# Layer-norm statistics schedule at the end of the retention phase: order of centring, squares, mean and mean subtraction across the engines

A Trainium2 kernel in raw Bass, reviewed for correctness before it was run.

## The reference

~~~python
import math
import jax, jax.numpy as jnp
from jax import lax
import numpy as np
D_MODEL = 2048
BATCH = 1
SEQ = 256
DEPTH = 2
DEC_BATCH = 8
DEC_SEQ = 8
PAST_LEN = 2048
PAGE_SIZE = 128
N_MIXERS = 2
N_RET_LAYERS = (DEPTH + 1) // 2
N_CONV_LAYERS = DEPTH // 2
N_META = 16
RET_HEADS = 8
RET_DK = D_MODEL // RET_HEADS
RET_DV = 2 * RET_DK
RET_QK = RET_HEADS * RET_DK
RET_V = RET_HEADS * RET_DV
CHUNK = 128
CONV_WIDTH = 3
CONV_E = D_MODEL
ROPE_BASE = 10000.0
LN_EPS = 1e-5
GN_EPS = 1e-6
DEEPNORM_ALPHA = (2.0 * DEPTH) ** 0.25
DEEPNORM_BETA = (8.0 * DEPTH) ** -0.25
kernel_name = "retnet_shortconv_hybrid_step"
def _decay_log():
    return jnp.log1p(-jnp.exp2(-5.0 - jnp.arange(RET_HEADS, dtype=jnp.float32)))
def layer_norm(x, g, b):
    xf = x.astype(jnp.float32)
    mu = jnp.mean(xf, axis=-1, keepdims=True)
    var = jnp.mean(jnp.square(xf - mu), axis=-1, keepdims=True)
    y = (xf - mu) * lax.rsqrt(var + LN_EPS)
    return (y * g.astype(jnp.float32) + b.astype(jnp.float32)).astype(x.dtype)
def rotary(t, pos):
    half = t.shape[-1] // 2
    freqs = ROPE_BASE ** (-jnp.arange(half, dtype=jnp.float32) * 2.0 / t.shape[-1])
    ang = pos.astype(jnp.float32)[:, None] * freqs[None, :]
    cos = jnp.cos(ang).astype(t.dtype)
    sin = jnp.sin(ang).astype(t.dtype)
    t1, t2 = t[..., :half], t[..., half:]
    return jnp.concatenate([t1 * cos - t2 * sin, t1 * sin + t2 * cos], axis=-1)
def retention_chunk(q, k, v, S):
    dt = q.dtype
    L = q.shape[2]
    lg = _decay_log()
    idx = jnp.arange(L, dtype=jnp.float32)
    diff = idx[:, None] - idx[None, :]
    dmask = jnp.exp(jnp.where(diff[None] >= 0, diff[None] * lg[:, None, None], -jnp.inf)).astype(dt)
    q_decay = jnp.exp((idx + 1.0)[None, :] * lg[:, None]).astype(dt)
    k_decay = jnp.exp((L - 1.0 - idx)[None, :] * lg[:, None]).astype(dt)
    s_decay = jnp.exp(L * lg).astype(dt)
    scores = jnp.einsum('bhld,bhmd->bhlm', q, k) * dmask
    out = (jnp.einsum('bhlm,bhmv->bhlv', scores, v)
           + jnp.einsum('bhld,bhdv->bhlv', q, S) * q_decay[:, :, None])
    S_new = S * s_decay[:, None, None] + jnp.einsum('bhmd,bhmv->bhdv', k * k_decay[:, :, None], v)
    return out, S_new
def retention_prompt(q, k, v):
    B = q.shape[0]
    S0 = jnp.zeros((B, RET_HEADS, RET_DK, RET_DV), q.dtype)
    out_meta, S = retention_chunk(q[:, :, :N_META], k[:, :, :N_META], v[:, :, :N_META], S0)
    def to_chunks(t):
        t = t[:, :, N_META:]
        b, h, l, d = t.shape
        return t.reshape(b, h, l // CHUNK, CHUNK, d).transpose(2, 0, 1, 3, 4)
    def step(S, qkv):
        qc, kc, vc = qkv
        o, S = retention_chunk(qc, kc, vc, S)
        return S, o
    S, outs = lax.scan(step, S, (to_chunks(q), to_chunks(k), to_chunks(v)))
    outs = outs.transpose(1, 2, 0, 3, 4).reshape(B, RET_HEADS, -1, RET_DV)
    return jnp.concatenate([out_meta, outs], axis=2), S
def retention_layer(h, pos, w_in, w_out, state):
    B, L, _ = h.shape
    proj = h @ w_in
    q, k, v, g = jnp.split(proj, [RET_QK, 2 * RET_QK, 2 * RET_QK + RET_V], axis=-1)
    q = q.reshape(B, L, RET_HEADS, RET_DK).transpose(0, 2, 1, 3)
    k = k.reshape(B, L, RET_HEADS, RET_DK).transpose(0, 2, 1, 3)
    v = v.reshape(B, L, RET_HEADS, RET_DV).transpose(0, 2, 1, 3)
    q = rotary(q, pos) * jnp.asarray(RET_DK ** -0.5, q.dtype)
    k = rotary(k, pos)
    if state is None:
        y, S_new = retention_prompt(q, k, v)
    else:
        y, S_new = retention_chunk(q, k, v, state.astype(q.dtype))
    yf = y.astype(jnp.float32)
    mu = jnp.mean(yf, axis=-1, keepdims=True)
    var = jnp.mean(jnp.square(yf - mu), axis=-1, keepdims=True)
    yn = ((yf - mu) * lax.rsqrt(var + GN_EPS)).astype(h.dtype)
    yn = yn.transpose(0, 2, 1, 3).reshape(B, L, RET_V)
    return (jax.nn.silu(g) * yn) @ w_out, S_new
def conv_layer(h, w_in, conv_w, w_out, state):
    L = h.shape[1]
    proj = h @ w_in
    b_gate, c_gate, v, z = jnp.split(proj, 4, axis=-1)
    u = c_gate * v
    if state is None:
        up = jnp.pad(u, ((0, 0), (CONV_WIDTH - 1, 0), (0, 0)))
    else:
        up = jnp.concatenate([state.astype(u.dtype), u], axis=1)
    conv = sum(conv_w[j] * up[:, j:j + L] for j in range(CONV_WIDTH))
    new_state = up[:, -(CONV_WIDTH - 1):]
    return (jax.nn.silu(z) * b_gate * conv) @ w_out, new_state
def setup_inputs(seed: int = 0) -> dict:
    key = jax.random.key(seed)
    ks = jax.random.split(key, 13)
    f32 = jnp.float32
    x_prompt = jax.random.normal(ks[0], (BATCH, SEQ, D_MODEL), f32)
    x_sample = jax.random.normal(ks[1], (DEC_BATCH, DEC_SEQ, D_MODEL), f32)
    gam = 1.0 - np.exp2(-5.0 - np.arange(RET_HEADS, dtype=np.float32))
    s_scale = jnp.asarray((1.0 / (1.0 - gam)) ** 0.5, f32)[None, None, :, None, None]
    state_ret = jax.random.normal(ks[2], (N_RET_LAYERS, DEC_BATCH, RET_HEADS, RET_DK, RET_DV), f32) * s_scale
    state_conv = jax.random.normal(ks[3], (N_CONV_LAYERS, DEC_BATCH, CONV_WIDTH - 1, CONV_E), f32)
    meta = jax.random.normal(ks[4], (N_META, D_MODEL), f32)
    w_ret_in = jax.random.normal(ks[5], (N_RET_LAYERS, D_MODEL, 2 * RET_QK + 2 * RET_V), f32) * D_MODEL ** -0.5
    w_ret_out = (jax.random.normal(ks[6], (N_RET_LAYERS, RET_V, D_MODEL), f32)
                 * (2.0 / (RET_V + D_MODEL)) ** 0.5 * DEEPNORM_BETA)
    w_conv_in = jax.random.normal(ks[7], (N_CONV_LAYERS, D_MODEL, 4 * CONV_E), f32) * D_MODEL ** -0.5
    conv_w = jax.random.normal(ks[8], (N_CONV_LAYERS, CONV_WIDTH, CONV_E), f32) * CONV_WIDTH ** -0.5
    w_conv_out = (jax.random.normal(ks[9], (N_CONV_LAYERS, CONV_E, D_MODEL), f32)
                  * (2.0 / (CONV_E + D_MODEL)) ** 0.5 * DEEPNORM_BETA)
    ln_g = 1.0 + 0.02 * jax.random.normal(ks[10], (DEPTH, D_MODEL), f32)
    ln_b = 0.02 * jax.random.normal(ks[11], (DEPTH, D_MODEL), f32)
    return {"x_prompt": x_prompt, "x_sample": x_sample, "state_ret": state_ret, "state_conv": state_conv,
            "meta": meta, "w_ret_in": w_ret_in, "w_ret_out": w_ret_out, "w_conv_in": w_conv_in,
            "conv_w": conv_w, "w_conv_out": w_conv_out, "ln_g": ln_g, "ln_b": ln_b}
def reference(x_prompt, x_sample, state_ret, state_conv, meta, w_ret_in, w_ret_out,
              w_conv_in, conv_w, w_conv_out, ln_g, ln_b):
    B = x_prompt.shape[0]
    xp = jnp.concatenate(
        [jnp.broadcast_to(meta[None].astype(x_prompt.dtype), (B, N_META, D_MODEL)), x_prompt], axis=1)
    xs = x_sample
    pos_p = jnp.arange(N_META + x_prompt.shape[1], dtype=jnp.int32)
    pos_s = PAST_LEN + jnp.arange(x_sample.shape[1], dtype=jnp.int32)
    alpha = jnp.asarray(DEEPNORM_ALPHA, xp.dtype)
    ret_p, ret_s, conv_p, conv_s = [], [], [], []
    for i in range(DEPTH):
        j = i // N_MIXERS
        if i % N_MIXERS == 0:
            mp, sp = retention_layer(xp, pos_p, w_ret_in[j], w_ret_out[j], None)
            ms, ss = retention_layer(xs, pos_s, w_ret_in[j], w_ret_out[j], state_ret[j])
            ret_p.append(sp)
            ret_s.append(ss)
        else:
            mp, sp = conv_layer(xp, w_conv_in[j], conv_w[j], w_conv_out[j], None)
            ms, ss = conv_layer(xs, w_conv_in[j], conv_w[j], w_conv_out[j], state_conv[j])
            conv_p.append(sp)
            conv_s.append(ss)
        xp = layer_norm(alpha * xp + mp, ln_g[i], ln_b[i])
        xs = layer_norm(alpha * xs + ms, ln_g[i], ln_b[i])
    y_prompt = xp[:, N_META:]
    y_sample = xs
    return (y_prompt, y_sample, jnp.stack(ret_p), jnp.stack(ret_s), jnp.stack(conv_p), jnp.stack(conv_s))
_drawn_inputs = setup_inputs
def setup_inputs(seed=0):
    import zlib
    import numpy as np
    out = dict(_drawn_inputs(seed))
    spreads = {}
    factors = {}
    for name, (base, spread) in spreads.items():
        noise = np.random.default_rng([zlib.crc32(name.encode()), seed]).standard_normal(out[name].shape)
        drawn = base * np.exp(spread * noise) if base else spread * noise
        out[name] = __import__('jax').numpy.asarray(drawn.astype(out[name].dtype))
    for name, factor in factors.items():
        out[name] = (out[name] * factor).astype(out[name].dtype)
    return out
~~~

## The kernel before

This version passed the check below.

Parts that the change does not touch are left out, as marked.

~~~python
from contextlib import ExitStack
import numpy as np
import concourse.bass as bass
from concourse import mybir
F32 = mybir.dt.float32
F32R = mybir.dt.float32r
ALU = mybir.AluOpType
ACT = mybir.ActivationFunctionType
P = 128
D = 2048
KT = D // P
SEQ, META, NB, DSEQ, PAST = 256, 16, 8, 8, 2048
NSAMP = NB * DSEQ
PROMPT = META + SEQ
T = PROMPT + NSAMP
WIDTH = 3
CUT = META - (WIDTH - 1)
N = T - CUT
NOUT = N - (WIDTH - 1)
NP_ = PROMPT - CUT
HEADS, DK, DV = 8, 256, 512
DKB, DVB = DK // P, DV // P
ALPHA = float(np.float32(4.0 ** 0.25))
LN_EPS, GN_EPS = 1e-5, 1e-6
KEY = [(0, 128), (128, 128), (256, 80)]
QRY = [(0, 128 - CUT), (128 - CUT, 128), (256 - CUT, 80)]
SC = [(0, NP_), (128 - CUT, NP_ - (128 - CUT)), (256 - CUT, 80)]
A_AT = [0, NP_ + NSAMP, NP_ + NSAMP + SC[1][1] + NSAMP]
A_LEN = A_AT[2] + 80
M_AT = [0, SC[0][1], SC[0][1] + SC[1][1]]
QD_AT = M_AT[2] + SC[2][1]
KD_AT = QD_AT + NSAMP
TAB = KD_AT + T
HALF = 1024
CPH = 32
RAW = 4
SPL = 2
NE = KT
CPE = 8
HEAD_CH = HEADS * CPH
CONV_CH = NE * CPE
OUT_CH = KT * 2
ROWS_U = 10
FIRST = 4
SUMS = KT - 2
SQS = (6, KT - 2)
TURN = 3
LESS = (KT, 13)
QS_AT = {5: (0,), 6: (1,), 7: (2,), 10: (3, 4), 11: (5,), 12: (6, 7), 13: (8,), 14: (9, 10), 15: (11,),
         16: (12, 13), 17: (14,), 18: (15,)}
KV_AT = {19: 0, 20: 1, 21: 2, 22: 3, 24: 4, 25: 5, 26: 6, 27: 7, 29: 8, 30: 9, 32: 10, 33: 11, 34: 12, 36: 13, 37: 14,
         39: 15}
KB_AT = {18: 0, 20: 1, 22: 2, 24: 3, 27: 4, 30: 5, 33: 6, 36: 7}
EARLY = (4, 9)
XC = 8
KV_NEXT = min(t for i, t in KV_AT.items() if i >= CPH) // 2
SA_AT = {5: 0, 7: 1, 12: 2, 14: 3, 16: 4, 17: 5, 18: 6, 20: 7}
def due(table, i, first=False, last=False):
    own = [(0, table[i])] if i in table and not last else []
    return own + ([(1, table[i + CPH])] if i + CPH in table and not first else [])
# ... lines 61 to 65 left out
def hybrid_step(nc, x_t, w_head, w_conv, w_cout, s_in, tables, trig, consts, lnp, cw, cs_in,
                y_t, s_prompt, s_out, cs_out):
    ctx = ExitStack()
    with ctx:
        def sb(name, shape, dt=F32):
            return ctx.enter_context(nc.sbuf_tensor(name, [P] + shape, dt))
        def count(name, per=1, credit=0):
            return Count(ctx.enter_context(nc.semaphore(name)), per, credit)
# ... lines 74 to 80 left out
        bank_p = [ctx.enter_context(nc.psum_tensor(f"proj{i}", [P, 512], F32)) for i in range(2)]
        bank_q = ctx.enter_context(nc.psum_tensor("qs", [P, 512], F32))
        bank_r = [ctx.enter_context(nc.psum_tensor(f"side{i}", [P, 512], F32)) for i in range(5)]
# ... lines 84 to 92 left out
        def rb(name, shape, dt=F32):
            return ret.enter_context(nc.sbuf_tensor(name, [P] + shape, dt))
# ... lines 95 to 198 left out
        def square_used(n, k):
            return (n_qs[n].sem, n_qs[n].at(0, k + 1)) if k < SQS[n] else (n_qp[n].sem, k + 1 - SQS[n])
        def blk(k, n=0):
            c = slice(META if n else CUT, T)
            return acc[:, k, c] if isinstance(k, int) else acc[:, bass.ds(k, 1), c].rearrange("p a n -> p (a n)")
        def cols(ap, n):
            return ap[:, 2 * n:N]
        def conv_done(j, i):
# ... lines 207 to 252 left out
        def _(pool):
# ... lines 254 to 264 left out
            def store(h, b, back=0):
                pool.wait_ge(s_new.sem, s_new.at(h, 2 * b + 2, back))
                pool.sem_inc(passed.sem, 1)
                pool.dma_start(s_out[b, h - back], sb_[:, b % 4, :, :]).then_inc(sb_out[b % 4].sem, 16)
            def reload(h, b, back=0):
                pool.wait_ge(sb_out[b % 4].sem, sb_out[b % 4].at(h, 16 * (b // 4 + 1), back))
                pool.sem_inc(passed.sem, 1)
                nxt = s_in[b + 4, h - back] if b < NB - 4 else s_in[b + 4 - NB, h + 1 - back]
                pool.dma_start(sb_[:, b % 4, :, :], nxt).then_inc(sb_in[b % 4].sem, 16)
            def norm_zero(n):
                sem, v = sums_read(n, 0)
                pool.wait_ge(sem, v)
                pool.memset(ln_s4[:, :], 0.0)
                pool.memset(ln_qs[:, :], 0.0).then_inc(n_zero[n].sem, 1)
                pool.wait_ge(n_zero[n].sem, 1)
                pool.sem_inc(n_qs[n].sem, n_qs[n].credit)
            def add_sum(n, k):
                sem, v = sums_read(n, k)
                pool.wait_ge(sem, v)
                if k:
                    pool.wait_ge(n_su[n].sem, k)
                src, dst = cols(ln_s4 if k <= FIRST else ln_su, n), cols(ln_s4 if k < FIRST else ln_su, n)
                pool.tensor_tensor(dst, src, blk(k, n), ALU.add).then_inc(n_su[n].sem, 1)
            def add_square(n, slot, made, before):
                pool.wait_ge(n_sq[n].sem, made)
                pool.wait_ge(n_qs[n].sem, before)
                s = cols(ln_qs, n)
                pool.tensor_tensor(s, s, cols(ln_x[:, slot], n), ALU.add).then_inc(n_qs[n].sem, 1)
            def less_mean(n):
                pool.wait_ge(n_m[n].sem, 1)
                pool.wait_ge(n_x[n].sem, KT)
                for k in range(LESS[n]):
                    pool.tensor_tensor(blk(k, n), blk(k, n), cols(ln_m, n), ALU.subtract).then_inc(n_t[n].sem, 1)
            def head(h, first, last):
                if not first:
                    for b in range(KV_NEXT, NB):
                        store(h, b, 1)
                        reload(h, b - 1, 1)
                pool.wait_ge(y_ve.sem, y_ve.at(h))
                pool.tensor_tensor(rstd[:, :], gvar[:, :], mhalf[:, :], ALU.pow).then_inc(y_rs.sem, 1)
                if not last:
                    pool.wait_ge(a_f.sem, a_f.at(h, 3))
                    pool.sem_inc(passed.sem, 1)
                    pool.dma_start(tab[:, :], tables[h + 1, :, 0:TAB]).then_inc(tab_in.sem, 16)
                for b in range(KV_NEXT):
                    if b == 2:
                        pool.wait_ge(st_read.sem, st_read.at(h, 2))
                        pool.sem_inc(passed.sem, 1)
                        pool.dma_start(s_prompt[h], pst[:, :, :]).then_inc(st_out.sem, 16)
                    if b == 4:
                        pool.wait_ge(st_out.sem, h * 16 + 16)
                        pool.sem_inc(st_free.sem, 1)
                    if not last or b != 4:
                        store(h, b)
                    if last:
                        if b == 1:
                            norm_zero(0)
                        for k in {1: (0, 1), 2: (2, 3, 4, 5), 3: (6, 7, 8, 9, 10, 11), 4: (12, 13)}.get(b, ()):
                            add_sum(0, k)
                            if k in (9, 11):
                                for q in range(3 * (k // 2) - 12, 3 * (k // 2) - 9):
                                    add_square(0, q % TURN, q + 1, n_qs[0].at(0, q))
                    if last and b == 4:
                        store(h, b)
                    if b:
                        reload(h, b - 1)
                    elif not first:
                        reload(h, NB - 1, 1)
            head(0, True, False)
# ... lines 334 to 344 left out
            with pool.Fori(3, OUT_CH // 4 - 1) as j:
                for i in range(TURN):
                    add_square(1, i, n_sq[1].at(j, i - 5, 1), n_qs[1].at(j, i - 6, 1))
                for e in range(2):
                    pool.wait_ge(o_read.sem, o_read.at(j, e + 1))
                    pool.wait_ge(n_su[1].sem, 2 * j + e)
                    s = cols(ln_su, 1)
                    pool.tensor_tensor(s, s, blk(2 * j + e, 1), ALU.add).then_inc(n_su[1].sem, 1)
            for q in range(12, SQS[1]):
                add_square(1, q % TURN, q + 1, n_qs[1].at(0, q))
            less_mean(1)
# ... lines 356 to 361 left out
        def _(act):
            def round_chunk(base, r, per, i):
# ... lines 364 to 367 left out
                act.wait_ge(w_l.sem, r * per + (base + i + 1 - SPL + RAW))
                act.copy(w_hi[:, i % SPL, :], w_raw[:, i % RAW, :]).then_inc(w_h.sem, 1)
            act.sem_inc(st_read.sem, st_read.credit)
            act.wait_ge(touch_set.sem, 1)
            for c in range(XC):
                cs = slice(c * KT // XC, (c + 1) * KT // XC)
                act.wait_ge(x_in[c].sem, 16)
                act.copy(xh[:, cs, :], acc[:, cs, :]).then_inc(x_h.sem, 1)
                if c in (1, 5):
                    round_chunk(0, 0, CPH, c // 4)
# ... lines 378 to 384 left out
            def first_mean(n):
                act.wait_ge(n_first[n].sem, 1)
                act.activation(cols(ln_c, n), bank_q[:, 2 * n:N], ACT.Copy, scale=float(KT // FIRST)).then_inc(n_c[n].sem, 1)
            def square(n, slot, made):
                act.wait_ge(n_x[n].sem, made)
                x = cols(ln_x[:, slot], n)
                act.activation(x, x, ACT.Square).then_inc(n_sq[n].sem, 1)
            def head(h, first, last=False):
                act.activation(gate_touch[:, :], gate_touch[:, :], ACT.Silu).then_inc(gate_set.sem, 1)
                def s_round(t):
# ... lines 395 to 397 left out
                    act.wait_ge(s_q.sem, s_q.at(h, t - 1))
                    act.copy(s_hi[:, t % 2, :], sa[:, b % 2, t % 2, :]).then_inc(s_h.sem, 1)
                def z_round(*js):
                    for j in js:
                        act.wait_ge(z_f.sem, z_f.at(h, j + 1))
                        act.copy(z_hi[:, j, :], tmp[:, j % 2, 0:N]).then_inc(z_h.sem, 1)
                def side(i):
                    if first and i == 2:
                        act.wait_ge(con_in.sem, 16)
                        act.copy(fold[:, :], fold_raw).then_inc(fold_set.sem, 1)
                    if i == 4:
                        act.wait_ge(q_rot.sem, q_rot.at(h, 2))
                        act.copy(q_hi, q_raw).then_inc(q_h.sem, 1)
                        act.wait_ge(qs_t.sem, qs_t.at(h))
                        act.copy(qz_rows[:, :, :, 0:8],
                                 tmp[:, 0, 0:DKB * NSAMP].rearrange("p (d b r) -> p d b r", d=DKB, b=NB)
                                 ).then_inc(qz_h.sem, 1)
                    if i == 8:
                        act.wait_ge(k_rot.sem, k_rot.at(h, 2))
                        act.copy(kt_hi, k_raw).then_inc(k_h.sem, 1)
                    if i == 9:
                        act.wait_ge(k_d.sem, k_d.at(h))
                        for d in range(DKB):
                            src = k_dec[:, d, PROMPT:].rearrange("p (f n) -> p f n", f=2)
                            act.copy(st_k[:, d, :, 0, :], src)
                            act.copy(st_k[:, d, :, 1, :], src).then_inc(sk_h.sem, 1)
                    if 10 <= i <= 16 and i % 2 == 0:
                        g = 4 + (i - 10) // 2
                        act.wait_ge(w_lu.sem, w_lu.at(h, 2 * g + 2))
                        act.copy(v_t[:, g - 4, :], bank_p[g % 2][:, 0:T]).then_inc(p_act.sem, 1)
                    if i == 12:
                        for m in range(3):
                            rows = KEY[m][1]
                            src = (bank_r[3][0:rows, 256 * m:256 * m + 256] if m < 2 else bank_r[4][0:rows, 0:256])
                            act.wait_ge(kt_done.sem, kt_done.at(h, m + 1))
                            if m < 2:
                                act.copy(k_hi[0:rows, m, :], src).then_inc(kn_h.sem, 1)
                            else:
                                act.activation(k_hi[0:rows, m, :], src, ACT.Copy,
                                               scale=row_mask[0:rows, :]).then_inc(kn_h.sem, 1)
                    if i == 12:
                        act.wait_ge(ks_done.sem, ks_done.at(h))
                        act.copy(k_st[:, :, :], bank_r[0][:, :].rearrange("p (f n) -> p f n", f=2)).then_inc(ks_made.sem, 1)
                    if i in (13, 14):
                        for m in ((0, 1), (2,))[i - 13]:
# ... lines 443 to 445 left out
                            rows = KEY[m][1]
                            act.copy(a_hi[0:rows, A_AT[m]:A_AT[m] + n], at[0:rows]).then_inc(a_h.sem, 1)
                    if i == 16:
                        act.wait_ge(p_act.sem, p_act.at(h, 4))
                        for d in range(DVB):
                            src = v_t[:, d, PROMPT:].rearrange("p (f n) -> p f n", f=2)
                            act.copy(st_v[:, d, :, 0, :], src)
                            act.copy(st_v[:, d, :, 2, :], src).then_inc(sv_h.sem, 1)
                    if i == 17:
                        for m in range(3):
                            rows = KEY[m][1]
                            act.wait_ge(vt_done.sem, vt_done.at(h, m + 1))
                            act.copy(v_hi[0:rows, m, :], bank_r[m][0:rows, :]).then_inc(vn_h.sem, 1)
                    if i == 18:
                        for f in range(2):
                            act.wait_ge(vs_done.sem, vs_done.at(h, f + 1))
                            act.copy(v_st[:, f, :], bank_r[3 + f][:, :]).then_inc(vs_made.sem, 1)
                    if 18 <= i <= 24 and i % 2 == 0:
                        g = 8 + (i - 18) // 2
                        act.wait_ge(w_lu.sem, w_lu.at(h, 2 * g + 2))
                        act.activation(gate[:, g - 8, :], bank_p[g % 2][:, 0:N], ACT.Silu).then_inc(p_act.sem, 1)
                    if i == 19:
                        act.wait_ge(s_q.sem, s_q.at(h, 2 * NB))
                        act.copy(y_f[:, 0, :], bank_q[:, :]).then_inc(yf_h.sem, 1)
                    if i == 24:
                        z_round(3)
                    if i in (23, 24):
                        d = i - 23
                        act.wait_ge(st_done.sem, st_done.at(h, d + 1))
                        act.copy(pst[:, d, :], bank_q[:, :]).then_inc(st_read.sem, 1)
                    if i == 23:
                        z_round(0, 1, 2)
                    for back, b in due(KB_AT, i, first):
                        kb_make(h, b, back)
                for i in range(CPH):
                    if i > 1 and i - 1 not in EARLY or i == 1 and not first:
                        round_chunk(0, h, CPH, i)
                    if i in EARLY:
                        round_chunk(0, h, CPH, i + 1)
                    side(i)
                    for t in QS_AT.get(i, ()):
                        s_round(t)
                    if last and i == 29:
                        first_mean(0)
                    if last and i >= 30:
                        for k in range(TURN * (i - 30), TURN * (i - 29)):
                            square(0, k % TURN, k + 1)
                round_chunk(0, h, CPH, CPH)
            head(0, True)
            with act.Fori(1, HEADS - 1) as h:
                head(h, False)
            head(HEADS - 1, False, True)
            def norm(n, first):
                act.activation(gate_touch[:, :], gate_touch[:, :], ACT.Sqrt).then_inc(gate_set.sem, 1)
                for k in range(first, KT):
                    if n == 0 and k == 9:
                        round_chunk(HEAD_CH, 0, CPE, 1)
                    square(n, k % TURN, k + 1)
                    if k == (11, KT - 1)[n]:
                        act.wait_ge(n_mean[n].sem, 1)
                        act.copy(cols(ln_m, n), bank_r[0][:, 2 * n:N]).then_inc(n_m[n].sem, 1)
                act.wait_ge(n_f[n].sem, 3)
                act.activation(cols(ln_v[:, 1], n), cols(ln_v[:, 0], n), ACT.Sqrt).then_inc(n_sd[n].sem, 1)
            def add_bias(n, k):
                act.activation(blk(k, n), blk(k, n), ACT.Identity, bias=lnt[:, 1, n, k:k + 1]).then_inc(n_o[n].sem, 1)
            norm(0, 6)
            act.wait_ge(ln_in.sem, 16)
            for k in range(KT):
                act.wait_ge(n_s[0].sem, k + 1)
                act.activation(xh[:, k, CUT:T], blk(k), ACT.Identity, bias=lnt[:, 1, 0, k:k + 1]).then_inc(n_h[0].sem, 1)
                if k in (10, 14):
                    round_chunk(HEAD_CH, 0, CPE, k // 4)
            def conv_hi(j):
                act.wait_ge(c_m.sem, c_m.at(j))
                act.copy(m_hi[:, bass.ds(j, 1), :].rearrange("p a n -> p (a n)"), m_f[:, :]).then_inc(c_mh.sem, 1)
            def conv(j, done):
                act.activation(gate_touch[:, :], gate_touch[:, :], ACT.Silu).then_inc(gate_set.sem, 1)
                for i in range(CPE):
                    if i > done:
                        round_chunk(HEAD_CH, j, CPE, i)
                    if done:
                        for back, b in due(KB_AT, i, last=True):
                            kb_make(HEADS, b, back)
                    if done and i >= 4:
                        for k in range(4 * i - 16, 4 * i - 12):
                            act.wait_ge(n_l[0].sem, k + 1)
                            add_bias(0, k)
                    if i == 3:
                        act.wait_ge(w_lu.sem, conv_done(j, 2))
                        act.copy(c_sb[:, :], bank_p[0][:, 0:N]).then_inc(c_c.sem, 1)
                    if i == 6:
                        act.wait_ge(w_lu.sem, conv_done(j, 5))
# ... lines 538 to 543 left out
            def out_chunks(j):
                for i in range(1, 4 if isinstance(j, int) and j == OUT_CH // 4 - 1 else 5):
                    round_chunk(HEAD_CH + CONV_CH, j, 4, i)
                    if i == 2 and isinstance(j, int) and j == 2:
                        first_mean(1)
                    if i == 1 and not isinstance(j, int):
                        for q in range(TURN):
                            square(1, q, n_x[1].at(j, q - 5, 1))
            for j in range(3):
                out_chunks(j)
# ... lines 554 to 561 left out
        def _(dve):
            f = lambda ap: ap.bitcast(F32)
            TT = dve.tensor_tensor
# ... lines 565 to 588 left out
            def kv_update(h, t, back):
                b, bank = t // 2, bank_r[3 + t % 2]
                if t % 2 == 0:
                    dve.wait_ge(sb_in[b % 4].sem, sb_in[b % 4].at(h, 16 * (b // 4 + 1), back))
# ... lines 593 to 596 left out
            def centre(n, k, slot, free):
                if free is not None:
                    dve.wait_ge(*free)
                dve.wait_ge(n_c[n].sem, 1)
                TT(cols(ln_x[:, slot], n), blk(k, n), cols(ln_c, n), ALU.subtract).then_inc(n_x[n].sem, 1)
            def centre_blocks(n, ks):
                for k in ks:
                    dve.wait_ge(*sums_read(n, k))
                    centre(n, k, k % TURN, square_used(n, k - TURN) if k >= TURN else None)
            def head(h, first, last=False):
# ... lines 607 to 633 left out
                def side(i):
# ... lines 635 to 670 left out
                    if i == 12:
                        for m in range(3):
                            rows = KEY[m][1]
                            src = (bank_r[3][0:rows, 256 * m:256 * m + 256] if m < 2 else bank_r[4][0:rows, 0:256])
                            dve.wait_ge(kn_h.sem, kn_h.at(h, max(m + 1, 2)))
                            o, hi = k_lo[0:rows, m, :], f(k_hi[0:rows, m, :])
# ... lines 677 to 681 left out
                    if i in (13, 14):
                        ms = ((0, 1), (2,))[i - 13]
                        for m in ms:
                            rows, n, bank = KEY[m][1], SC[m][1], bank_r[(1, 2, 0)[m]]
                            dve.wait_ge(sc_done.sem, sc_done.at(h, m + 1))
                            if m >= 2:
# ... lines 688 to 702 left out
                    if i == 17:
                        for m in range(3):
                            rows = KEY[m][1]
                            dve.wait_ge(vn_h.sem, vn_h.at(h, m + 1))
                            TT(v_lo[0:rows, m, :], bank_r[m][0:rows, :], f(v_hi[0:rows, m, :]), ALU.subtract).then_inc(vn_l.sem, 1)
                    if i == 19:
                        dve.wait_ge(s_new.sem, s_new.at(h, 0))
# ... lines 710 to 712 left out
                    if i in (19, 20):
                        for t in ((0, 1), (2,))[i - 19]:
                            rows = QRY[t][1]
                            dve.wait_ge(y_done.sem, y_done.at(h, t + 1))
                            dve.bn_stats(stat[0:rows, t, :], bank_r[t][0:rows, :]).then_inc(y_st.sem, 1)
                            dve.wait_ge(y_st.sem, y_st.at(h, t + 1))
                            dve.sem_inc(passed.sem, 1)
# ... lines 720 to 723 left out
                    if i == 21:
                        dve.wait_ge(y_rs.sem, y_rs.at(h))
                        for t in range(3):
                            rows = QRY[t][1]
                            dve.tensor_scalar(y_n[0:rows, t, :], bank_r[t][0:rows, :], mv[0:rows, t, 0:1],
                                              rstd[0:rows, t:t + 1], ALU.subtract, ALU.mult).then_inc(y_nm.sem, 1)
                    if i in (23, 24):
                        for j in range(3) if i == 23 else (3,):
                            dve.wait_ge(yt_done.sem, yt_done.at(h, j + 1))
                            dve.wait_ge(p_act.sem, p_act.at(h, 5 + j))
                            if j >= 2:
                                dve.wait_ge(z_l.sem, z_l.at(h, j - 1))
                            TT(tmp[:, j % 2, 0:N], bank_r[j % 3][:, 0:N], gate[:, j, :], ALU.mult).then_inc(z_f.sem, 1)
                            dve.wait_ge(z_h.sem, z_h.at(h, j + 1))
                            TT(z_lo[:, j, :], tmp[:, j % 2, 0:N], f(z_hi[:, j, :]), ALU.subtract).then_inc(z_l.sem, 1)
                    if i >= 25:
                        out_read(i - 25)
                    for back, t in due(KV_AT, i - 1, first):
                        kv_update(h, t, back)
                for i in range(CPH):
                    if i == 24:
                        side(i)
                        rest_chunk(0, h, CPH, i)
                    else:
                        if i > 1 or i == 1 and not first:
                            rest_chunk(0, h, CPH, i)
                        side(i)
                    for t in QS_AT.get(i, ()):
                        s_rest(t)
                    if last and i >= 29:
                        centre_blocks(0, range(TURN * (i - 29), TURN * (i - 28)))
                if not last:
                    rest_chunk(0, h, CPH, CPH)
                out_read(7)
            head(0, True)
            with dve.Fori(1, HEADS - 1) as h:
                head(h, False)
            head(HEADS - 1, False, True)
            def norm(n):
                centre_blocks(n, range(9, KT) if n == 0 else (KT - 1,))
                if n == 0:
                    for i in range(2):
                        rest_chunk(HEAD_CH, 0, CPE, i)
                v = [cols(ln_v[:, i], n) for i in range(3)]
                dve.wait_ge(n_m[n].sem, 1)
                TT(v[1], cols(ln_m, n), cols(ln_c, n), ALU.subtract).then_inc(n_f[n].sem, 1)
                dve.wait_ge(n_f[n].sem, 1)
                TT(v[0], v[1], v[1], ALU.mult).then_inc(n_f[n].sem, 1)
                dve.wait_ge(n_f[n].sem, 2)
                dve.wait_ge(n_qp[n].sem, KT - SQS[n])
                dve.scalar_tensor_tensor(v[0], bank_r[1][:, 2 * n:N], LN_EPS, v[0], add, ALU.subtract).then_inc(n_f[n].sem, 1)
                def less(ks):
                    for k in ks:
                        TT(blk(k, n), blk(k, n), cols(ln_m, n), ALU.subtract).then_inc(n_t2[n].sem, 1)
                less(range(LESS[n], min(LESS[n] + 2, KT)))
                dve.wait_ge(n_sd[n].sem, 1)
                dve.reciprocal(v[2], v[1]).then_inc(n_f[n].sem, 1)
                less(range(LESS[n] + 2, KT))
                dve.wait_ge(n_f[n].sem, 4)
                dve.wait_ge(ln_in.sem, 16)
                def rest(k):
                    dve.wait_ge(n_h[0].sem, k + 1)
                    dve.scalar_tensor_tensor(xl[:, k, CUT:T], blk(k), lnt[:, 1, 0, k:k + 1], f(xh[:, k, CUT:T]), add,
                                             ALU.subtract).then_inc(n_l[0].sem, 1)
                for k in range(KT):
                    if k < LESS[n]:
                        dve.wait_ge(n_t[n].sem, k + 1)
                    else:
                        dve.wait_ge(n_t2[n].sem, k - LESS[n] + 1)
                    dve.scalar_tensor_tensor(blk(k, n), blk(k, n), lnt[:, 0, n, k:k + 1], v[2], ALU.mult,
# ... lines 794 to 802 left out
            def conv(j, done):
                for i in range(CPE):
                    if i > done:
                        rest_chunk(HEAD_CH, j, CPE, i)
                    if done:
                        for back, t in due(KV_AT, i - 1, last=True):
                            kv_update(HEADS, t, back)
                    if i == 0:
# ... lines 811 to 843 left out
            def conv_all(j, done):
                conv(j, done)
                rest_chunk(HEAD_CH, j, CPE, CPE)
                if done:
                    for back, t in due(KV_AT, CPE - 1, last=True):
                        kv_update(HEADS, t, back)
                conv_end(j)
# ... lines 851 to 859 left out
            def out_chunks(j):
                for i in range(1, 4 if isinstance(j, int) and j == OUT_CH // 4 - 1 else 5):
# ... lines 862 to 864 left out
                    if i == 3 and isinstance(j, int) and j == OUT_CH // 4 - 1:
                        centre_blocks(1, (14,))
                block_read(j, 1)
            for j in range(3):
# ... lines 869 to 880 left out
        def _(pe):
# ... lines 882 to 886 left out
            def turn(out, src):
                n = src.shape[0]
                return pe.transpose(out, src if src.dtype == F32 else src.bitcast(F32), ident[0:n, 0:n])
            def proj(base, r, per, i, bank, n, rhs_h, rhs_l, first, last, by_block=None):
                wh, wl = w(w_hi, i % SPL), w(w_lo, i % SPL)
                pe.wait_ge(w_h.sem, r * per + (base + i + 1))
# ... lines 893 to 914 left out
            def first_mean(n):
                pe.wait_ge(n_su[n].sem, FIRST)
                mm(bank_q[:, 2 * n:N], ones, cols(ln_s4, n), start=True, stop=True).then_inc(n_first[n].sem, 1)
            def head(h, first, last=False):
                def y_turn(*js):
                    pe.wait_ge(y_nm.sem, y_nm.at(h, 3))
# ... lines 921 to 926 left out
                def side(i):
# ... lines 928 to 964 left out
                    if i == 17:
                        pe.wait_ge(sv_l.sem, sv_l.at(h, DVB))
                        pe.wait_ge(kn_l.sem, kn_l.at(h, 3))
                        for half in range(2):
                            for d in range(DVB):
                                x = turn(bank_r[3 + half][:, P * d:P * d + P],
                                         st_v[:, d, half].rearrange("p c n -> p (c n)"))
                            x.then_inc(vs_done.sem, 1)
                    if i == 18:
                        pe.wait_ge(vn_l.sem, vn_l.at(h, 3))
                        pe.wait_ge(a_l.sem, a_l.at(h, 3))
                        for t in range(2):
                            rows = QRY[t][1]
                            for m in range(t + 1):
                                at = A_AT[m] + QRY[t][0] - SC[m][0]
                                x = three(bank_r[t][0:rows, :], a_hi[:, at:at + rows], a_lo[:, at:at + rows],
                                          v_hi[:, m, :], v_lo[:, m, :], m == 0, m == t)
                            x.then_inc(y_done.sem, 1)
# ... lines 983 to 1004 left out
                    if i == 19:
                        rows = QRY[2][1]
                        o = bank_r[2][0:rows, :]
                        pe.wait_ge(yf_l.sem, yf_l.at(h))
                        mm(o, fold[:, :], y_f[:, 0, :], start=True, stop=False)
# ... lines 1010 to 1045 left out
                        if g < 6:
                            pe.wait_ge(p_dve.sem, p_dve.at(h, g - 1))
                        else:
                            pe.wait_ge(p_act.sem, p_act.at(h, g - 5))
                    c0, k0 = (CUT if kept else 0), 8 * (i % 2)
                    def ready(k):
                        pe.wait_ge(x_l.sem, (k0 + k) * XC // KT + 1)
                    proj(0, h, CPH, i, bank_p[g % 2], T - c0, lambda k: xh[:, k0 + k, c0:T],
                         lambda k: xl[:, k0 + k, c0:T], i % 2 == 0, i % 2 == 1, ready if first and i < 2 else None)
                    side(i)
                for i in range(24, CPH):
                    out(i)
                    side(i)
                    if last and i == 28:
                        first_mean(0)
            head(0, True)
            with pe.Fori(1, HEADS - 1) as h:
                head(h, False)
            head(HEADS - 1, False, True)
            def norm(n, early=False):
                mean, sq = bank_r[0][:, 2 * n:N], bank_r[1][:, 2 * n:N]
                def squares(ks):
                    for k in ks:
                        pe.wait_ge(n_sq[n].sem, k + 1)
                        mm(sq, ones, cols(ln_x[:, k % TURN], n), start=False, stop=(k == KT - 1)).then_inc(n_qp[n].sem, 1)
                def means(ks):
                    for k in ks:
                        pe.wait_ge(*sums_read(n, k))
                        x = mm(mean, ones, blk(k, n), start=False, stop=(k == KT - 1))
                    return x
                def start(squared):
                    pe.wait_ge(n_qs[n].sem, n_qs[n].at(0, SQS[n]))
                    mm(sq, ones, cols(ln_qs, n), start=True, stop=False)
                    squares(range(SQS[n], squared))
                    pe.wait_ge(n_su[n].sem, SUMS)
                    mm(mean, ones, cols(ln_su, n), start=True, stop=False)
                if n == 0:
                    start(9)
                    means(range(SUMS, KT)).then_inc(n_mean[n].sem, 1)
                    squares(range(9, KT))
                elif early:
                    start(SUMS)
                    means(range(SUMS, KT - 1))
                else:
                    squares(range(SUMS, KT - 1))
                    means((KT - 1,)).then_inc(n_mean[n].sem, 1)
                    squares((KT - 1,))
            norm(0)
            def conv(j, at, first):
                def group(i):
                    return (0, 1, 0, 1, 0, 0, 1, 1)[i], 8 * (0, 0, 1, 1, 0, 1, 0, 1)[i]
                for i in range(CPE):
                    bank, k0 = group(i)
                    bank, c0 = bank_p[bank], (CUT if i < 4 else META)
                    if i in (0, 1, 4, 6) and not (first and i < 4):
                        if i == 0:
                            pe.wait_ge(c_z.sem, c_z.at(j, 0))
                        if i == 1:
                            pe.wait_ge(c_b.sem, c_b.at(j, 0))
                        if i == 4:
                            pe.wait_ge(c_c.sem, c_c.at(j))
                        if i == 6:
                            pe.wait_ge(c_v.sem, c_v.at(j, 2))
                    def ready(k):
                        pe.wait_ge(n_l[0].sem, k0 + k + 1)
                    proj(HEAD_CH, at, CPE, i, bank, T - c0, lambda k: xh[:, k0 + k, c0:T],
                         lambda k: xl[:, k0 + k, c0:T], i in (0, 1, 4, 6), i in (2, 3, 5, 7),
                         ready if first and i in (0, 2) else None)
                    if first:
                        for back, t in due(KV_AT, i, last=True):
                            kv_multiply(HEADS, t, back)
            conv(0, 0, True)
            with pe.Fori(1, NE) as j:
                conv(j, j, False)
            def out_conv(j, first=False):
                for i in range(4):
                    g, k0 = i // 2, 8 * (i % 2)
                    if i % 2 == 0 and not first:
                        pe.wait_ge(o_read.sem, o_read.at(j, g - 1))
                    def ready(k):
# ... lines 1126 to 1141 left out
def head_tables():
    pos = np.concatenate([np.arange(PROMPT), np.tile(PAST + np.arange(DSEQ), NB)]).astype(np.float32)
# ... lines 1144 to 1151 left out
    for h in range(HEADS):
# ... lines 1153 to 1158 left out
        tables[h, :, QD_AT:QD_AT + NSAMP] = np.exp((inner[PROMPT:] + 1) * lg[h]) * DK ** -0.5
        last = np.where(samp < 0, PROMPT - 1, DSEQ - 1)
        tables[h, :, KD_AT:KD_AT + T] = np.exp((last - inner) * lg[h])
        tables[:, :, TAB + h] = np.exp(DSEQ * lg[h])
    con = np.zeros((P, 3 * P + 8), np.float32)
# ... lines 1164 to 1171 left out
def kernel(x_prompt, x_sample, state_ret, state_conv, meta, w_ret_in, w_ret_out,
# ... lines 1173 to 1175 left out
    A = np.asarray
# ... lines 1177 to 1211 left out
    aps = {k: nc.dram_tensor(k, v.shape, F32, kind="ExternalInput").ap() for k, v in ins.items()}
    aps |= {k: nc.dram_tensor(k, s, F32, kind="ExternalOutput").ap() for k, s in outs.items()}
# ... lines 1214 to 1221 left out
~~~

## The change

The first layer norm overlaps more of its variance work with the last output chunks of the final head. VectorE centres blocks 9 to 13 before it reads the last pair of output blocks, and TensorE accumulates squares 6 to 13 before it turns to the mean. ScalarE copies the mean out of PSUM only after its last square. That copy then also tells GpSimd that every centring read is done, so GpSimd's separate wait on the centring count is dropped.

~~~diff
--- before.py
+++ after.py
@@ -291,9 +291,8 @@
                 s = cols(ln_qs, n)
                 pool.tensor_tensor(s, s, cols(ln_x[:, slot], n), ALU.add).then_inc(n_qs[n].sem, 1)
             def less_mean(n):
                 pool.wait_ge(n_m[n].sem, 1)
-                pool.wait_ge(n_x[n].sem, KT)
                 for k in range(LESS[n]):
                     pool.tensor_tensor(blk(k, n), blk(k, n), cols(ln_m, n), ALU.subtract).then_inc(n_t[n].sem, 1)
             def head(h, first, last):
                 if not first:
@@ -500,11 +499,10 @@
                 for k in range(first, KT):
                     if n == 0 and k == 9:
                         round_chunk(HEAD_CH, 0, CPE, 1)
                     square(n, k % TURN, k + 1)
-                    if k == (11, KT - 1)[n]:
-                        act.wait_ge(n_mean[n].sem, 1)
-                        act.copy(cols(ln_m, n), bank_r[0][:, 2 * n:N]).then_inc(n_m[n].sem, 1)
+                act.wait_ge(n_mean[n].sem, 1)
+                act.copy(cols(ln_m, n), bank_r[0][:, 2 * n:N]).then_inc(n_m[n].sem, 1)
                 act.wait_ge(n_f[n].sem, 3)
                 act.activation(cols(ln_v[:, 1], n), cols(ln_v[:, 0], n), ACT.Sqrt).then_inc(n_sd[n].sem, 1)
             def add_bias(n, k):
                 act.activation(blk(k, n), blk(k, n), ACT.Identity, bias=lnt[:, 1, n, k:k + 1]).then_inc(n_o[n].sem, 1)
@@ -751,17 +749,19 @@
                     for t in QS_AT.get(i, ()):
                         s_rest(t)
                     if last and i >= 29:
                         centre_blocks(0, range(TURN * (i - 29), TURN * (i - 28)))
-                if not last:
+                if last:
+                    centre_blocks(0, range(9, 14))
+                else:
                     rest_chunk(0, h, CPH, CPH)
                 out_read(7)
             head(0, True)
             with dve.Fori(1, HEADS - 1) as h:
                 head(h, False)
             head(HEADS - 1, False, True)
             def norm(n):
-                centre_blocks(n, range(9, KT) if n == 0 else (KT - 1,))
+                centre_blocks(n, (14, 15) if n == 0 else (15,))
                 if n == 0:
                     for i in range(2):
                         rest_chunk(HEAD_CH, 0, CPE, i)
                 v = [cols(ln_v[:, i], n) for i in range(3)]
@@ -1072,20 +1072,20 @@
                     for k in ks:
                         pe.wait_ge(*sums_read(n, k))
                         x = mm(mean, ones, blk(k, n), start=False, stop=(k == KT - 1))
                     return x
-                def start(squared):
+                def start():
                     pe.wait_ge(n_qs[n].sem, n_qs[n].at(0, SQS[n]))
                     mm(sq, ones, cols(ln_qs, n), start=True, stop=False)
-                    squares(range(SQS[n], squared))
+                    squares(range(SQS[n], SUMS))
                     pe.wait_ge(n_su[n].sem, SUMS)
                     mm(mean, ones, cols(ln_su, n), start=True, stop=False)
                 if n == 0:
-                    start(9)
+                    start()
                     means(range(SUMS, KT)).then_inc(n_mean[n].sem, 1)
-                    squares(range(9, KT))
+                    squares(range(SUMS, KT))
                 elif early:
-                    start(SUMS)
+                    start()
                     means(range(SUMS, KT - 1))
                 else:
                     squares(range(SUMS, KT - 1))
                     means((KT - 1,)).then_inc(n_mean[n].sem, 1)
~~~

## The check

The check is the build for the chip, then a run in the instruction-level simulator with its race detector on. The run must end, and the outputs must be finite and agree with the reference within bounds. The ways it can end:

A. it passes
B. a data race: two accesses to the same memory (SBUF, PSUM or DRAM) that nothing orders, a PSUM bank conflict among them
C. a semaphore race: a wait that different increments can meet, or an increment or clear that is not ordered with a wait and can change what the wait sees
D. deadlock or hang: instructions wait on each other for ever, whether the build finds the cycle, the simulator stops, or the run times out
E. NaN or inf turns up in an output or on the way
F. wrong values: finite, but they differ from the reference by more than the check allows
G. a read of memory that was never written or still holds another tile's data, or an access out of bounds
H. the build refuses the kernel: no space, an operand or instruction that the hardware rules do not allow, or a check of the builder such as low-precision accumulation
I. the chip stops the program with an error

## The review, before the run

**Dropped wait in `less_mean` (WAR on `blk(k)`).** GpSimd overwrites `blk(k)`, which VectorE reads in `centre` and TensorE reads in `means`.
- GpSimd now waits only for `n_m`. ScalarE's copy that raises `n_m` follows the whole square loop. Its last pass, `square(n, k % TURN, k + 1)` with k = 15, waits for `n_x >= 16`, the same count as the removed `n_x[n].sem, KT`.
- ScalarE runs in order, so `n_m` implies all 16 centring reads. This would have failed for n = 0 with the old copy at k = 11, but the copy moved too.
- TensorE's reads are covered by `act.wait_ge(n_mean[n].sem, 1)`.
- For n = 1 the copy already sat after square 15, so its order is unchanged.

**Deadlock through the earlier centring (least trusted).** VectorE now runs centre 9..13 before `out_read(7)`, and `centre` waits for used slots.
- The inputs exist. Each `out_read(g)` appears to give blocks 2g and 2g+1, so `out_read(6)` in `side(31)` covers block 13.
- Centre 9 needs `n_qp >= 1`, which is TensorE's square 6. TensorE must have finished `out(31)`. That needs chunk 31's low part, made by `rest_chunk` at i = 31 before `side(31)`, and bank releases no later than `out_read(6)`.
- `start()` then needs `n_qs` for six squares. GpSimd adds 0..2 at k = 9 and 3..5 at k = 11, which need only `out_read(4)` and `out_read(5)`. ScalarE makes squares 3..5 at i = 31.
- ScalarE then runs `round_chunk(0, h, CPH, CPH)` and square 6. At k = 9 it runs `round_chunk(HEAD_CH, 0, CPE, 1)`, whose visible wait needs low parts only through the last head chunk. VectorE finished those before centring.
- After that the ring of three slots advances: centre 10 and 11 need squares 7 and 8, centre 12 needs `n_qp >= 4` (square 9), and centre 13 needs 5 (square 10). None needs the mean or `out_read(7)`.
- TensorE's squares 11..13 need centres 11..13, all before `out_read(7)`. Only then does TensorE wait for `n_su >= 14`, supplied by `add_sum` 0..13, and for blocks 14 and 15. VectorE supplies those right after centre 13.
- Centre 14 and 15 need `n_qp` 6 and 7 (squares 11 and 12), issued before the means. There is no cycle.

**Moved mean copy.** ScalarE waits for `n_mean` after square 15. TensorE raises `n_mean` before squares 14 and 15, so it does not depend on that copy. GpSimd and VectorE wait for `n_m` later, and nothing ScalarE needs before its copy comes from them after that wait.

**Counts.** For n = 0 `n_qp` gets 8 + 2 = 10, equal to `KT - SQS[0]`. For n = 1 `range(14, 14)` is empty, then 1 + 1 = 2. Centring covers 0..8, 9..13 and 14, 15, each once. In the other heads the `else` keeps `rest_chunk(0, h, CPH, CPH)`.

**PSUM.** Squares use `bank_r[1]` and the mean uses `bank_r[0]`. The `start=True` of the mean clears bits only in its own bank (the Trainium skill's PSUM page), so the open square group survives.
- The old `start(9)` did not wait for `out_read(7)` before writing either bank, so `out(31)` cannot use them in a version that passed. The new order waits for at least as much.
- VectorE reads `bank_r[1]` only after `n_qp` is complete. ScalarE reads `bank_r[0]` after `n_mean`.

**Slots and scratch.** The three `ln_x` slots were already in use at i = 29..31, so no new memory is touched early. `ln_m` is written later than before and all its readers wait for `n_m`.

**Numerics.** Operands and accumulation order within each bank are the same, so values do not change.

The rest of the doubt lies in the omitted waits of `out`, `out_read` and `round_chunk`.

A 0.92, B 0.02, C 0.01, D 0.03, E 0.002, F 0.01, G 0.003, H 0.004, I 0.001

Forecast: A

## The result

The version passed the check.

## Which parts matter

Each of these was run through the same check:

- the change without its part at lines 295 to 295 (from `pool.wait_ge(n_x[n].sem, KT)`) of the kernel before: passed the check
- the change without its part at lines 504 to 506 (from `if k == (11, KT - 1)[n]:`) of the kernel before: deadlocked ("DeadlockException: Deadlock detected! / simulate(): machine quiescent with 51 timeline(s) still parked — deadlock: /   core 0 I-2087: parked on SemWait { wait: SyncWait { sync_type: semaphore, id: 212, ant_name: Some("ln0_mean_done"), wait_mode: sem_ge_imm, wait_value: Some(1), wait_reg: None }, receive_overhead_ns: 8 }")
- the change without its part at lines 755 to 755 (from `if not last:`) of the kernel before: deadlocked ("DeadlockException: Deadlock detected! / simulate(): machine quiescent with 61 timeline(s) still parked — deadlock: /   core 0 I-2081: parked on SemWait { wait: SyncWait { sync_type: semaphore, id: 204, ant_name: Some("ln0_centred"), wait_mode: sem_ge_imm, wait_value: Some(10), wait_reg: None }, receive_overhead_ns: 8 }")

## Why

**GpSimd without its centring wait.** `less_mean(0)` overwrites all 16 blocks, since `LESS = (KT, 13)`. VectorE's `centre` reads the same blocks. What orders the two is now the chain through ScalarE:
- The copy `act.copy(cols(ln_m, n), bank_r[0][:, 2 * n:N]).then_inc(n_m[n].sem, 1)` stands after the square loop.
- The loop's last pass, `square(n, k % TURN, k + 1)` with k = 15, waits for `n_x` at 16. That is the count GpSimd used to wait for.
- TensorE's reads of the blocks are covered by `act.wait_ge(n_mean[n].sem, 1)`.

The full version passed with the race detector on. With the old wait left in it passed too, so that wait was redundant here. Dropping it while the copy still stood at k = 11, with TensorE in its old order, would have left the centring of blocks 12 to 15 unordered with GpSimd's subtraction (not run).

**The place of ScalarE's mean copy.** The run without this part shows that the move is needed.
- In code order, ScalarE then runs squares up to 11, the wait for `n_mean`, and only afterwards square 12.
- TensorE runs squares 6 to 13, then the means with their increment of `n_mean`. Its square 12 needs `n_sq` at 13.
- ScalarE therefore waits for a mean that stands behind square 12, and TensorE waits for a square that stands behind ScalarE's wait. `n_sq` stays at 12.

The message names `ln0_mean_done` with `wait_value: Some(1)`, which fits this wait. In the full version ScalarE asks for the mean only after square 15, and TensorE raises `n_mean` before its squares 14 and 15.

**VectorE's centring of blocks 9 to 13.** Three slots go round, so `centre(k)` waits for the use of square k - 3. Centre 9 to 13 need `n_qp` at 1 to 5, that is squares 6 to 10. All of these stand before the means in `start()`, so centring ahead of `out_read(7)` cannot wait on that read.

The run without the new line leaves blocks 9 to 13 uncentred, since `norm` begins at block 14.
- In code order, ScalarE's square 9 needs `n_x` at 10, and VectorE has raised it to 9.
- VectorE's next increment is centre 14, which first needs `n_qp` at 6, that is square 11.
- TensorE has added squares 6 to 8 and needs square 9 from ScalarE.

The three wait in a ring. The message shows `ln0_centred` with `wait_value: Some(10)`.

**TensorE's order.** The early centring relies on it. With the old `start(9)`, square 9 stood behind the means of blocks 14 and 15. Centre 12 needs square 9 and would stand before `out_read(7)`, which appears to supply those blocks. That pair should deadlock (not run).

**Counts and PSUM.** `n_qp` for n = 0 reaches 8 + 2 = 10, equal to `KT - SQS[0]`. Squares stay in `bank_r[1]` and means in `bank_r[0]`, each in the same order as before, so values do not change.

**Not settled.** The bodies of `out`, `out_read`, `sums_read` and most of `round_chunk` are not printed. That the messages' semaphore names belong to `n_mean[0]` and `n_x[0]` is read from the names and values. No run tells whether the TensorE reorder alone, with VectorE's old order restored in both places, would pass.

## On a chip

The pass covers the simulator's model of ordering and accumulation. By the Trainium skill's page "PSUM — Partial Sum Buffer", the chip gives no error when one group clears another's written-bits. The code keeps the two open groups in separate banks, but no chip run is shown.

## The review in hindsight

The forecast was right. The deciding steps were that "`n_m` implies all 16 centring reads" and the walk round the three slots, which found that none of centres 9 to 13 needs the mean or `out_read(7)` (its words: "None needs the mean or `out_read(7)`").

The sentence "This would have failed for n = 0 with the old copy at k = 11, but the copy moved too." is right about the implication: a copy at k = 11 would not stand for all 16 centring reads. What the review leaves out is a second reason for the move. With the new TensorE order the old place deadlocks, as the run without that part shows. The printed lines gave this: `squares(range(SQS[n], SUMS))` needs square 12 before the means, and ScalarE would wait for the mean after square 11.

The doubt about the omitted waits of `round_chunk`, which ScalarE calls at k = 9, was fair. If the `ln0_centred` wait at 10 is ScalarE's square 9, then ScalarE passed that call although VectorE could not get past centre 14; in that run `out_read(7)` stood ahead of centre 14. In the full version square 9 must come before centre 12, which stands ahead of `out_read(7)`, so the pass shows that the call does not need that read.

## What to carry to other kernels

When one engine's order round a ring of slots changes, write down for each other engine what stands before its next wait. Here TensorE's longer run of squares deadlocked against ScalarE's mean wait until that wait moved behind the last square. When a wait is dropped, look for a later signal that already implies the same count on an in-order engine, and check where that signal is raised. When work moves from one place to another, count the union of both ranges: losing one of them stopped the slot ring.
